# A change to a kernel

A Trainium2 kernel in raw Bass. Each change is traced through the code before it is run; then its result is given, and at the end why.

## The inputs

From the reference program:

~~~python
D_MODEL = 2048
BATCH = 1
SEQ = 256
DEPTH = 1
CONV_WIDTH = D_MODEL // 2
CONV_K = 3
HEAD_DIM = 128
ATTN_WIDTH = D_MODEL // 2
N_HEADS = ATTN_WIDTH // HEAD_DIM
D_FF = 4 * D_MODEL
BLOCK_Q = 128
EPS = 1e-6
SPLIT_SIZES = (CONV_WIDTH, CONV_WIDTH, CONV_WIDTH,
               ATTN_WIDTH, ATTN_WIDTH, ATTN_WIDTH,
               N_HEADS, D_MODEL, D_MODEL)
IN_COLS = sum(SPLIT_SIZES)
SPLIT_POINTS = tuple(int(v) for v in np.cumsum(SPLIT_SIZES)[:-1])
ATTN_WIDTH_2 = D_MODEL // 2
ATTN_HEAD_DIM = 128
N_ATTN_HEADS = ATTN_WIDTH_2 // ATTN_HEAD_DIM
SSM_WIDTH = D_MODEL - ATTN_WIDTH_2
SSM_HEAD_DIM = 64
N_SSM_HEADS = SSM_WIDTH // SSM_HEAD_DIM
N_SSM_GROUPS = 2
SSM_HEADS_PER_GROUP = N_SSM_HEADS // N_SSM_GROUPS
D_STATE = 128
SSM_CONV = 4
SSM_CHUNK = 256
SSM_CONV_CH = SSM_WIDTH + 2 * N_SSM_GROUPS * D_STATE
MOBA_BLOCK = 256
MOBA_TOPK = 3
MOBA_Q_CHUNK = 32
REL_BUCKETS = 32
REL_MAX_DIST = 128
FFN_DIM = 5632
FFN_CONV = 3
_drawn_inputs = setup_inputs
def setup_inputs(seed=0):
    out = dict(first_inputs(seed))
    for name, value in second_inputs(seed + 1).items():
        if name != "x":
            out[name + "_2"] = value
    return out
def setup_inputs(seed=0):
    import zlib
    import numpy as np
    out = dict(_drawn_inputs(seed))
    spreads = {}
    factors = {'g_mix': 2.786,
     'b_gate': 8.0,
     'g_mlp': 3.231,
     'g_final': 2.797,
     'b_ada_2': 3.964,
     'norm_mix_g_2': 3.108,
     'rel_bias_2': 3.818,
     'attn_norm_g_2': 5.19,
     'conv_ssm_b_2': 32.357,
     'd_skip_2': 196.433,
     'ssm_norm_g_2': 5.956,
     'norm_ffn_g_2': 3.938,
     'conv_ffn_b_2': 21.662}
    for name, (base, spread) in spreads.items():
        noise = np.random.default_rng([zlib.crc32(name.encode()), seed]).standard_normal(out[name].shape)
        drawn = base * np.exp(spread * noise) if base else spread * noise
        out[name] = __import__('jax').numpy.asarray(drawn.astype(out[name].dtype))
    for name, factor in factors.items():
        out[name] = (out[name] * factor).astype(out[name].dtype)
    return out
~~~

## The kernel

This version passes the check below. Parts that the changes do not touch are left out, as marked.

~~~python
from collections import namedtuple
from contextlib import ExitStack
import numpy as np
import concourse.bass as bass
from concourse import mybir
from concourse.alu_op_type import AluOpType as ALU
F32 = mybir.dt.float32
F32R = mybir.dt.float32r
ACT = mybir.ActivationFunctionType
AX_X = mybir.AxisListType.X
P = 128
T = 256
# ... lines 13 to 18 left out
SSM_HEADS = 16
# ... lines 20 to 42 left out
IDENT_AT, LEOL_AT, SPARE_AT, MASK_AT, FLIP_AT, CONST_N = 0, 128, 512, 768, 1152, 1280
GROUP1 = 2 * FF_BLOCKS
GROUP2 = 2 * FFN_BLOCKS + NC
STREAM = [("gate", 16), ("conv_in", 16), ("conv_mul", 8), ("v", 8), ("qk", 16), ("gate2", 16), ("branch", 16), ("mix", 16),
          ("ff", FF_GROUPS * GROUP1), ("in2", 20), ("heads", 3 * N_HEADS), ("out2", 16),
          ("ffn", FFN_GROUPS * GROUP2)]
PAIR0, _n = {}, 0
for _name, _size in STREAM:
    PAIR0[_name] = _n
    _n += _size // 2
ADA0 = {"gate": 0, "conv_in": 10, "v": 26, "qk": 32, "mix": 48, "ff": 64}
NORMS = ["n1", "n2", "n3", "n3b", "ng0", "ng1", "na", "n4", "n5"]
NTH = {_name: _i + 1 for _i, _name in enumerate(NORMS)}
CHUNKS = {"h%d" % (_i + 1): NC * _i for _i in range(4)}
HEAD_SLOTS = 3 * N_HEADS
TAPS = {"conv_mul": 0, "in2_conv": 24, "up": 24 + 3 * CONV_CH}
# ... lines 59 to 65 stand in the diff
        ctx.enter_context(nc.sbuf_tensor("arena", [P, NC * 2 * T + Z_BLOCKS * T + 8], F32))
        placed = {}
        def sb(name, shape, dt=F32):
            placed[name] = (nc.sbuf_base + 31) // 32 * 32
            return ctx.enter_context(nc.sbuf_tensor(name, shape, dt))
        def rounded(name, shape, over, at):
            return nc.alloc_sbuf_tensor_at(name, shape, F32R, offset=placed[over] + 4 * at)
        sems = {}
        def sem(name):
            if name not in sems:
                sems[name] = ctx.enter_context(nc.semaphore(name.replace(".", "_")))
            return sems[name]
        U = nc.alloc_sbuf_tensor_at("U", [P, NC, 2 * T], F32R, offset=base)
        G = nc.alloc_sbuf_tensor_at("G", [P, NC, 2, T], F32, offset=base)
        Z = nc.alloc_sbuf_tensor_at("Z", [P, Z_BLOCKS, T], F32, offset=base + NC * 2 * T * 4)
# ... lines 81 to 87 left out
        c_rows = [Z[:, 40:44, :].rearrange("p a t -> p (a t)"), Z[:, 32:36, :].rearrange("p a t -> p (a t)")]
        vec = sb("vec", [P, VEC_N])
        con = sb("con", [P, CONST_N])
        ones = sb("ones", [P, P])
# ... lines 92 to 94 left out
        scratch = sb("scratch", [P, 3072])
        small = sb("small", [P, 496])
# ... lines 97 to 104 left out
        wf_raw = scratch[:, 2816:2944].rearrange("p (k n) -> p k n", k=NC)
        wdt_raw = scratch[:, 2560:2816].rearrange("p (k n) -> p k n", k=NC)
        rel = sb("rel", [REL_BUCKETS + 1, 8])
        relhot = Z[0:REL_BUCKETS + 1, 36:38, :].rearrange("p a t -> p (a t)")[:, 0:REL_W]
        relrow = Z[0:8, 38:40, :].rearrange("p a t -> p (a t)")[:, 0:REL_W]
        bank = [ctx.enter_context(nc.psum_tensor(f"bank{i}", [P, 512], F32)) for i in range(8)]
        std = bank[4][:, T:2 * T]
        ident = con[:, IDENT_AT:IDENT_AT + P]
        LEOL = con[:, LEOL_AT:LEOL_AT + 384]
        LEO, LE = LEOL[:, 0:256], LEOL[:, 0:128]
        GT = con[:, SPARE_AT + P:SPARE_AT + 2 * P]
# ... lines 116 to 118 left out
        def V(name, i=0, n=1):
            return vec[:, bass.ds(VEC_AT[name] + i, n)]
        def work(i):
            return scratch[:, i * T:(i + 1) * T]
        half = [work(0), work(1)]
        total = [work(2), work(3)]
        gate_total = [work(2), work(6)]
        wide = [work(4), work(5)]
        narrow_rows = scratch[0:32, 1024:1536]
        conv = [work(6), work(7)]
        half2 = [work(8), work(9)]
        sig = [work(10), work(11)]
        c_sigs = [scratch[:, 1024:2048], scratch[:, 2048:3072]]
        adaf = ada_w[:, :, :].rearrange("p a b -> p (a b)")
# ... lines 133 to 150 stand in the diff
        ssg = work(9)
        R_group, ss_group = [R2, work(9)], [work(2), work(3)]
        bank_of_sum = {"n3b": 7, "ng0": 3, "ng1": 5}
        def flat(ap):
            return ap.rearrange("p a t -> p (a t)")
        def zb(i, n=1):
            return flat(Z[:, bass.ds(i, n), :])
        def xb(i, n=1):
            return flat(X[:, bass.ds(i, n), :])
        def ob(buf, i, part):
            return flat(buf[:, bass.ds(i, 1), part * T:(part + 1) * T])
        block = ctx.enter_context(nc.Block())
        def piece(sp, pair, s, tiles, tile_pair, first=False):
            if not first:
                sp.wait_ge(sem("w_split"), 4 * pair + s + 1)
            cols = tiles.shape[2]
            lo, up = (0, PIECE) if s % 2 == 0 else (PIECE, cols)
            if cols < 2 * PIECE:
                cut = (cols // P + 1) // 2 * P
                lo, up = (0, cut) if s % 2 == 0 else (cut, cols)
            src = tiles[bass.ds(2 * tile_pair + s // 2, 1), :, lo:up].rearrange("a p c -> (a p) c")
# ... lines 172 to 176 left out
        def cast_high0(act, A, slot):
            act.wait_ge(sem("w_landed%d" % slot), 16)
            A(w_hi[:, slot, :], w_raw[:, slot, :], ACT.Copy).then_inc(sem("w_high"), 1)
        def load_c_row(engine, n):
            engine.dma_start(c_rows[n], bass.AP(t["c_row"].tensor, n * ADA_K, [[0, P], [1, ADA_K]]))\
                .then_inc(sem("c_landed"), 16)
        def ssm_y(dve, STT, j):
            dve.wait_ge(sem("ssm.out"), 2 * j + 2)
            STT(zb(2 * j), zb(2 * j), V("d_skip", j), bank[5][:, 0:256], ALU.mult, ALU.add)\
                .then_inc(sem("ssm.y"), 1)
        @block.sync
        def _(sp):
# ... lines 189 to 216 left out
            for n, (m, size) in enumerate(OUT_PARTS):
                sp.wait_ge(sem("final.out"), n + 1)
                sp.dma_start(t["out"][:, m:m + size, :], Z[:, m:m + size, :]).then_inc(sem("out_stored"), 16)
            sp.wait_ge(sem("out_stored"), 16 * len(OUT_PARTS))
        @block.tensor
        def _(pe):
            def mm(out, lhsT, rhs, start, stop):
                return nc.tensor.matmul(out, lhsT, rhs, start=start, stop=stop, skip_group_check=True)
# ... lines 225 to 273 left out
            def sum_squares(name, source=None):
# ... lines 275 to 282 left out
                mm(out[:, 0:T], ones[:, :], squares, True, True).then_inc(sem("norm.summed"), 1)
# ... lines 284 to 287 left out
            for b in range(2):
                last = mm(bank[6][:, b:b + 1], ss[:, b * P:(b + 1) * P], ones[:, 0:1], b == 0, True)
# ... lines 290 to 292 left out
            def narrow(w, rows, nth):
                pe.wait_ge(sem("wn_split"), nth)
                for k in range(NC):
                    last = mm(bank[5][0:rows, :], w[:, k, :], H[:, k, :], k == 0, k == NC - 1)
                last.then_inc(sem("soft.rows"), 1)
            def turn_narrow(heads, nth):
                pe.wait_ge(sem("soft.copied"), nth)
                pe.wait_ge(sem("sel_ready"), 2)
                sel = small[0:2 * heads, SEL_AT[heads]:SEL_AT[heads] + heads]
# ... lines 302 to 312 left out
            mm(bank[5][0:40, 0:128], log_cols[:, 0, :], LE, True, False)
            mm(bank[5][0:40, 128:384], log_cols[:, 0, :], LEO, False, False)
            mm(bank[5][0:40, 256:384], log_cols[:, 1, :], LE, False, True).then_inc(sem("f.summed"), 1)
# ... lines 316 to 319 left out
            def attention(name, tl, k_step, k0, v0, fill, out_sem, out0, ahead):
                def scores(h):
# ... lines 322 to 325 left out
                    q, k = tl.qs[h % 2], zb(k0 + k_step * h)
# ... lines 327 to 337 left out
                def turn_probs(h):
# ... lines 339 to 341 left out
                    for b in range(3):
                        last = nc.tensor.transpose(bank[6][:, b * P:(b + 1) * P], tl.prob[h % 2][:, b * P:(b + 1) * P], ident)
                    last.then_inc(sem(name + ".p_turned"), 1)
                def mix(h):
# ... lines 346 to 349 left out
                    mm(bank[7][:, 0:256], tl.vtok[h % 2][:, 0:128], tl.probT[h % 2][:, 0:256], True, False)
                    mm(bank[7][:, 128:256], tl.vtok[h % 2][:, 128:256], tl.probT[h % 2][:, 256:384], False, True)\
# ... lines 352 to 363 left out
            pe.wait_ge(sem("f.rows"), 1)
# ... lines 365 to 387 left out
            pe.wait_ge(sem("rel_ones"), 1)
            mm(bank[6][0:8, 0:REL_W], rel[:, :], relhot, True, True).then_inc(sem("rel_made"), 1)
            keep_warm(9)
            sum_squares("n3")
            sum_squares("n3b", "ff")
            keep_warm(14)
            def turn_channels(n):
                b, q = n // 2, n % 2
                if n == 0:
                    pe.wait_ge(sem("in2_conv.out"), 8)
                    pe.wait_ge(sem("ssm.steps"), 2)
                if n >= 2:
                    pe.wait_ge(sem("xdt_ready"), n - 1)
                for j in range(4):
# ... lines 402 to 407 stand in the diff
            narrow(wdt, 32, 2)
            pair_of_units(PAIR0["in2"] + 6, H, NC)
            turn_narrow(16, 2)
            pair_of_units(PAIR0["in2"] + 7, H, NC)
# ... lines 412 to 417 stand in the diff
            def scores(h):
                pe.wait_ge(sem("at2.q"), h + 1)
                pe.wait_ge(sem("at2.k"), h + 1)
                if h:
                    pe.wait_ge(sem("at2.exps"), 2 * h)
                q, k = at2.qs[h % 2], zb(36 + h % 2)
                mm(bank[2][:, 0:128], q[:, 0:128], k[:, 0:128], True, False)
                mm(bank[2][:, 128:384], q[:, 128:256], k, False, False)
                pe.wait_ge(sem("relb_landed%d" % (h % 2)), 16 * (h // 2 + 1))
                mm(bank[2][:, 0:128], flip, relb[h % 2][:, 128:256], False, False)
                mm(bank[2][:, 128:384], flip, relb[h % 2], False, True).then_inc(sem("at2.scores"), 1)
            def turn(h):
                pe.wait_ge(sem("at2.v"), h + 1)
                if h:
# ... lines 432 to 443 left out
                for b in range(3):
                    last = nc.tensor.transpose(bank[6][:, b * P:(b + 1) * P], at2.prob[h % 2][:, b * P:(b + 1) * P], ident)
                last.then_inc(sem("at2.p_turned"), 1)
            def mix(h):
                pe.wait_ge(sem("at2.v_copied"), h + 1)
                pe.wait_ge(sem("at2.p_copied"), h + 1)
                if h:
                    pe.wait_ge(sem("at2.out"), 2 * h)
                mm(bank[7][:, 0:256], at2.vtok[h % 2][:, 0:128], at2.probT[h % 2][:, 0:256], True, False)
                mm(bank[7][:, 128:256], at2.vtok[h % 2][:, 128:256], at2.probT[h % 2][:, 256:384], False, True)\
                    .then_inc(sem("at2.mixed"), 1)
            def state_products():
                pe.wait_ge(sem("in2_conv.out"), CONV_CH)
                pe.wait_ge(sem("rel_made"), 1)
                for grp in range(2):
# ... lines 459 to 471 stand in the diff
                if h == 0:
                    pe.wait_ge(sem("xdt_ready"), 4)
                elif h % 2 == 0:
                    pe.wait_ge(sem("ssm.y"), j)
                o = bank[5][rows:rows + 64, 0:256]
                o2 = bank[5][rows:rows + 64, 128:256]
                w = ssm_w[h % 2]
                mm(o, xd[:, h * 64:(h + 1) * 64], w[:, 0:256], True, False)
                mm(o2, xd[:, 1024 + h * 64:1024 + (h + 1) * 64], w[:, 256:384], False, True).then_inc(sem("ssm.out"), 1)
            def head_slot(i):
                h, what = i // 3, i % 3
                between = None
                if what == 2:
                    between = lambda: scores(h)
                elif what == 0 and i:
                    between = lambda: turn(h - 1)
                unit(PAIR0["heads"] + i // 2, i % 2, H, NC, between=between)
                if what == 0 and i:
                    mix(h - 1)
                if i == 0:
# ... lines 492 to 499 stand in the diff
            for i in range(HEAD_SLOTS):
                head_slot(i)
            def half_unit(pair, slot, half, first=0, end=FIRST_CHUNKS):
                if first == 0:
                    pe.wait_ge(sem("w_split"), CREDIT + 4 * pair + slot + 1)
                for c in range(first, end):
                    k = 8 * half + c
                    if slot == 0:
                        pe.wait_ge(sem("out2.operand"), k + 1)
                    lhs = slice(c * P, (c + 1) * P)
                    start, stop = k == 0, k == NC - 1
                    if c % 2 == 0:
                        mm(bank[slot][:, :], w_hi[:, slot, lhs], B[:, k, :], start, False)
                        last = mm(bank[slot][:, T:2 * T], w_lo[:, slot, lhs], B[:, k, 0:T], False, stop)
# ... lines 514 to 579 left out
        def _(act):
            A = nc.scalar.activation
            def cast_high(pair, par, h):
# ... lines 583 to 585 left out
                A(w_hi[:, slot, :], w_raw[:, slot, :], ACT.Copy).then_inc(sem("w_high"), 1)
            def load_sqrt():
                A(small[:, 16:17], epsb[:, 0:1], ACT.Sqrt)
            def load_sigmoid():
                A(small[:, 16:17], V("g_mix"), ACT.Sigmoid)
            def load_ada(chunk, slot):
                act.wait_ge(sem("ada_acc"), chunk)
                act.dma_start(ada_w[:, slot, :], t["w_ada"][bass.ds(chunk, 1)].rearrange("a p c -> (a p) c"))\
                    .then_inc(sem("ada_landed%d" % slot), 16)
            def take_half(pair, par, scale=1.0, slot=None):
# ... lines 596 to 598 left out
                A(half[par], src[:, T:2 * T], ACT.Copy, scale=scale).then_inc(sem("halves"), 1)
# ... lines 600 to 609 left out
            def first_chunks(i):
                act.wait_ge(sem("x_landed%d" % i), 16)
                for k in range(4 * i, 4 * i + 4):
                    A(H[:, k, 0:T], X[:, k, :], ACT.Copy, scale=V("g_mix", k)).then_inc(sem("h_high"), 1)
# ... lines 614 to 641 left out
            A(small[:, 0:2], bank[6][:, 0:2], ACT.Sqrt, bias=epsb[:, 0:1], scale=1.0 / D).then_inc(sem("n1.stdtok"), 1)
# ... lines 643 to 648 left out
            A(wf[:, :, 0:8], wf_raw, ACT.Copy).then_inc(sem("wn_high"), 1)
# ... lines 650 to 654 left out
            def copy_narrow(rows, nth):
                act.wait_ge(sem("soft.rows"), nth)
                A(narrow_rows[0:rows, :], bank[5][0:rows, :], ACT.Copy).then_inc(sem("soft.copied"), 1)
            copy_narrow(16, 1)
            act.wait_ge(sem("wdt_landed"), 16)
            A(wdt[:, :, 0:16], wdt_raw, ACT.Copy).then_inc(sem("wn_high"), 1)
            for i in range(2):
                for par in range(2):
                    plain(PAIR0["conv_in"] + i, par, ADA0["conv_in"] + 2 * i + par)
                    if 2 * i + par == 2:
                        act.wait_ge(sem("soft.nabs"), 1)
                        A(small[:, 64:80], small[:, 80:96], ACT.Exp).then_inc(sem("soft.exp"), 1)
                        act.wait_ge(sem("soft.exp"), 1)
                        A(small[:, 96:112], small[:, 64:80], ACT.Ln, bias=1.0).then_inc(sem("soft.ln"), 1)
            act.wait_ge(sem("con_landed"), 32)
            act.wait_ge(sem("sel_ready"), 4)
            A(ident_r[:, :], ident, ACT.Copy).then_inc(sem("con_rounded"), 1)
            A(MASK_r[:, :], MASK, ACT.Copy).then_inc(sem("con_rounded"), 1)
# ... lines 673 to 676 left out
            A(decay_rows[:, :], bank[5][0:40, 0:384], ACT.Copy).then_inc(sem("f.rows_high"), 1)
            with act.Fori(0, 4) as i:
                for par in range(2):
# ... lines 680 to 682 left out
                    A(ob(B, 2 * i + par, 0), wide[par], ACT.Copy).then_inc(sem("conv_mul.high"), 1)
# ... lines 684 to 691 left out
            def attention(name, tl, q0, q_step, fill, ahead):
                def scale_q(h):
                    if h >= 2:
                        act.wait_ge(sem(name + ".scores"), h - 1)
                    A(tl.qs[h % 2], zb(q0 + q_step * h), ACT.Copy, scale=HEAD_SCALE).then_inc(sem(name + ".q_scaled"), 1)
                def copy_values(h):
# ... lines 698 to 700 left out
                    A(tl.vtok[h % 2], bank[4 + h % 2][:, 0:256], ACT.Copy).then_inc(sem(name + ".v_copied"), 1)
                def exps(h):
# ... lines 703 to 705 left out
                    for b, (lo, up) in enumerate(((0, 128), (128, 384))):
                        c = 128 + 2 * h + b
                        A(tl.prob[h % 2][:, lo:up], bank[2 + h % 2][:, lo:up], ACT.Exp, bias=small[:, c:c + 1],
                          accum_out=small[:, c + 16:c + 17]).then_inc(sem(name + ".exps"), 1)
                def copy_probs(h):
# ... lines 711 to 713 left out
                    A(tl.probT[h % 2], bank[6][:, 0:384], ACT.Copy).then_inc(sem(name + ".p_copied"), 1)
                def high(h):
                    act.wait_ge(sem(name + ".mixed"), h + 1)
                    A(ob(B, 8 + h, 0), bank[7][:, 0:256], ACT.Copy).then_inc(sem(name + ".high"), 1)
# ... lines 718 to 748 left out
            with act.Fori(0, 8) as i:
                for par in range(2):
                    pair, m = PAIR0["branch"] + i, 2 * i + par
                    act.wait_ge(sem("branch.gated"), 2 * m + 2)
                    A(sig[par], flat(G[:, bass.ds(m, 1), 0, :]), ACT.Sigmoid, bias=V("b_gate", m)).then_inc(sem("gates_open"), 1)
                    A(wide[par], flat(G[:, bass.ds(m, 1), 1, :]), ACT.Sigmoid, bias=V("b_gate", 16 + m)).then_inc(sem("gates_open"), 1)
                    act.wait_ge(sem("piece_used"), CREDIT + 4 * pair + 2 * par + 2)
                    A(half[par], bank[par][:, T:2 * T], ACT.Copy).then_inc(sem("halves_b"), 1)
                    A(half2[par], bank[2 + par][:, T:2 * T], ACT.Copy).then_inc(sem("halves_b"), 1)
# ... lines 758 to 761 left out
                    A(ob(U, m, 0), conv[par], ACT.Copy).then_inc(sem("merged_high"), 1)
            c_sigmoid(1)
            with act.Fori(0, 8) as i:
                for par in range(2):
# ... lines 766 to 770 left out
                    A(ob(H, m, 0), xb(m), ACT.Copy, scale=V("g_mlp", m)).then_inc(sem("h_high"), 1)
# ... lines 772 to 820 left out
                if between:
                    between()
                conv_sigmoid(i, 0)
                plain(PAIR0["in2"] + i, 1, cast_ahead=cast_ahead)
                act.wait_ge(sem("in2.z_raw"), i + 1)
                A(sig[1], zb(2 * i + 1), ACT.Sigmoid).then_inc(sem("z_sig"), 1)
            def soft_steps():
                A(small[:, 480:496], V("a_log", 0, 16), ACT.Exp).then_inc(sem("a_exp"), 1)
                act.wait_ge(sem("soft.nabs"), 2)
                A(small[:, 224:256], small[:, 256:288], ACT.Exp).then_inc(sem("soft.exp"), 1)
                act.wait_ge(sem("soft.exp"), 2)
                A(small[:, 288:320], small[:, 224:256], ACT.Ln, bias=1.0).then_inc(sem("soft.ln"), 1)
            channels_and_gate(0, cast_ahead=True)
            with act.Fori(1, 6) as i:
                channels_and_gate(i)
# ... lines 836 to 844 stand in the diff
                    act.wait_ge(sem("at2.p_turned"), h - 1)
                for b, (lo, up) in enumerate(((0, 128), (128, 384))):
                    c = 128 + 2 * h + b
                    A(at2.prob[h % 2][:, lo:up], bank[2][:, lo:up], ACT.Exp, bias=small[:, c:c + 1],
                      accum_out=small[:, c + 16:c + 17]).then_inc(sem("at2.exps"), 1)
            def copy_values(h):
                act.wait_ge(sem("at2.v_turned"), h + 1)
                if h >= 2:
                    act.wait_ge(sem("at2.mixed"), h - 1)
                A(at2.vtok[h % 2], bank[4][:, 0:256], ACT.Copy).then_inc(sem("at2.v_copied"), 1)
            def copy_probs(h):
                act.wait_ge(sem("at2.p_turned"), h + 1)
                A(at2.probT[h % 2], bank[6][:, 0:384], ACT.Copy).then_inc(sem("at2.p_copied"), 1)
            def take_out(h):
                act.wait_ge(sem("at2.mixed"), h + 1)
                if h >= 2:
                    act.wait_ge(sem("na.ss"), h - 1)
# ... lines 862 to 871 stand in the diff
                    act.wait_ge(sem("norm.squares"), NTH["ng0"])
                A(Z[:, 40:44, :], Z[:, 8 * grp:8 * grp + 8:2, :], ACT.Square).then_inc(sem("ssm.squared"), 1)
            def ssm_high(k):
                act.wait_ge(sem("ssm.normed"), k + 1)
                A(ob(B, k, 0), work(4 + k % 4), ACT.Copy).then_inc(sem("out2.high"), 1)
            def head_slot(i):
                h, what = i // 3, i % 3
                if what == 2:
                    exps(h)
                elif what == 0 and i:
                    copy_values(h - 1)
                    copy_probs(h - 1)
                plain(PAIR0["heads"] + i // 2, i % 2, scale=HEAD_SCALE if what == 0 else 1.0)
                if i < SSM_HEADS:
# ... lines 886 to 898 left out
            def attn_high(h):
                act.wait_ge(sem("attn.normed"), h + 1)
                A(ob(B, 8 + h, 0), attn_out[:, h, :], ACT.Copy).then_inc(sem("out2.high"), 1)
# ... lines 902 to 914 left out
            def gated_unit(name, pair, par, m, block, gate, squares, ahead=True, last=False, first=False, slot=None):
                if last or first:
                    cast_high(pair + 1, par, 0)
                take_half(pair, par, mod[:, bass.ds(gate + block, 1)], slot)
# ... lines 919 to 925 left out
                if squares:
                    act.wait_ge(sem(name + ".x"), m + 1)
                    A(wide[par], xb(block), ACT.Square).then_inc(sem(name + ".squared"), 1)
                    if name == "down":
                        A(zb(block), xb(block), ACT.Copy, scale=V("g_out", block)).then_inc(sem("down.gained"), 1)
# ... lines 931 to 943 left out
            def ffn_group(g, final):
                pair = PAIR0["ffn"] + 19 * g
                load_sigmoid()
                def up(i, cast_ahead=False):
# ... lines 948 to 959 left out
                    A(ob(U, i, 0), wide[0], ACT.Copy).then_inc(sem("u_high"), 1)
# ... lines 961 to 979 left out
        def _(dve):
            v = nc.vector
            TT, STT, TS = v.tensor_tensor, v.scalar_tensor_tensor, v.tensor_scalar
# ... lines 983 to 987 left out
            def split_low(pair, par, h):
                slot = 2 * par + h
                dve.wait_ge(sem("w_high"), 4 * pair + slot + 1)
                TT(w_lo[:, slot, :], w_raw[:, slot, :], w_hi[:, slot, :].bitcast(F32), ALU.subtract)\
                    .then_inc(sem("w_split"), 1)
            def add_halves(pair, par, out):
                dve.wait_ge(sem("halves"), units_with_half(pair, par))
                TT(out, bank[par][:, 0:T], half[par], ALU.add).then_inc(sem("bank_read"), 1)
# ... lines 996 to 1000 left out
            def add_ada(chunk, row, par):
                dve.wait_ge(sem("ada_landed%d" % par), turn_value(chunk, par))
                STT(ada_w[:, par, :], ada_w[:, par, :], 1.0, c_rows[row], ALU.mult, ALU.mult,
                    accum_out=ada_sum[:, bass.ds(chunk, 1)]).then_inc(sem("ada_acc"), 1)
# ... lines 1005 to 1016 left out
            v.memset(ones[:, :], 1.0).then_inc(sem("ones_ready"), 1)
# ... lines 1018 to 1023 left out
            def first_low(i):
                dve.wait_ge(sem("w_high"), i + 1)
                TT(w_lo[:, i, :], w_raw[:, i, :], w_hi[:, i, :].bitcast(F32), ALU.subtract).then_inc(sem("w_split"), 1)
            for i in range(4):
                for k in range(4 * i, 4 * i + 4):
                    dve.wait_ge(sem("h_high"), k + 1)
                    STT(H[:, k, T:2 * T], X[:, k, :], V("g_mix", k), H[:, k, 0:T].bitcast(F32), ALU.mult, ALU.subtract)\
# ... lines 1031 to 1047 left out
            def add_squares(n, size, other):
                dve.wait_ge(sem("x_squares"), n)
                link(TT(zb(0, size), zb(0, size), zb(other, size), ALU.add))
# ... lines 1051 to 1057 left out
            TT(ss[:, :], zb(0), zb(1), ALU.add).then_inc(sem("norm.squares"), 1)
# ... lines 1059 to 1070 left out
            link(v.reciprocal(small[:, 2:4], small[:, 0:2]))
            dve.wait_ge(sem("wn_high"), 1)
            TT(wf[:, :, 8:16], wf_raw, wf[:, :, 0:8].bitcast(F32), ALU.subtract).then_inc(sem("wn_split"), 1)
            silu_row(0)
            with dve.Fori(0, 5) as i:
                for par in range(2):
                    plain_normed("gate", PAIR0["gate"] + 3 + i, par, flat(G[:, bass.ds(i + 3, 1), par, :]),
                                 ADA0["gate"] + 2 * i + par)
            y, nabs, l = small[:, 48:64], small[:, 80:96], small[:, 96:112]
            logf = small[:, 112:128]
# ... lines 1081 to 1085 left out
            for heads in (8, 16):
                at = SEL_AT[heads]
                TT(small[0:2 * heads, at:at + heads], ident[0:2 * heads, 0:heads], ident[0:2 * heads, heads:2 * heads], ALU.add)\
# ... lines 1089 to 1092 left out
            TT(wdt[:, :, 16:32], wdt_raw, wdt[:, :, 0:16].bitcast(F32), ALU.subtract).then_inc(sem("wn_split"), 1)
# ... lines 1094 to 1096 left out
            for b in range(2):
                s = slice(8 * b, 8 * b + 8)
                link(STT(y[:, s], bank[4][:, s], small[:, 2 + b:3 + b], V("b_f", 0, 8), ALU.mult, ALU.add))
# ... lines 1100 to 1103 left out
            link(STT(logf, y, 0.0, l, ALU.min, ALU.subtract))
# ... lines 1105 to 1111 left out
            TT(decay_rows[32:40, :], bank[5][32:40, 0:384], decay_rows[32:40, :].bitcast(F32), ALU.subtract)\
                .then_inc(sem("f.rows"), 1)
            with dve.Fori(0, 4) as i:
                for par in range(2):
# ... lines 1116 to 1124 left out
                    STT(conv[par][:, 1:T], u[:, 0:T - 1], V("conv_w", 8 + m), conv[par][:, 1:T], ALU.mult, ALU.add)\
                        .then_inc(sem("tap"), 1)
                    dve.wait_ge(sem("tap"), 3 * m + 2)
                    STT(conv[par][:, 2:T], u[:, 0:T - 2], V("conv_w", m), conv[par][:, 2:T], ALU.mult, ALU.add)\
# ... lines 1129 to 1133 left out
                    TT(ob(B, m, 1), wide[par], ob(B, m, 0).bitcast(F32), ALU.subtract).then_inc(sem("branch.operand"), 1)
# ... lines 1135 to 1144 left out
            def attention(name, tl, fill, out_sem):
                def maxes(h):
                    dve.wait_ge(sem(name + ".scores"), h + 1)
                    for b, (lo, up) in enumerate(((0, 128), (128, 384))):
                        c = 128 + 2 * h + b
                        v.tensor_reduce(small[:, c:c + 1], bank[2 + h % 2][:, lo:up], AX_X, ALU.max, negate=True)\
                            .then_inc(sem(name + ".maxes"), 1)
                def normalise(h):
                    dve.wait_ge(sem(name + ".exps"), 2 * h + 2)
                    c = 144 + 2 * h
                    link(v.reciprocal(small[:, c + 16:c + 18], small[:, c:c + 2]))
                    for b, (lo, up) in enumerate(((0, 128), (128, 384))):
                        TS(tl.prob[h % 2][:, lo:up], tl.prob[h % 2][:, lo:up], small[:, c + 16 + b:c + 17 + b], None, ALU.mult)\
                            .then_inc(sem(name + ".probs"), 1)
                def finish(h):
                    dve.wait_ge(sem(name + ".high"), h + 1)
                    TT(ob(B, 8 + h, 1), bank[7][:, 0:256], ob(B, 8 + h, 0).bitcast(F32), ALU.subtract)\
# ... lines 1162 to 1177 left out
            with dve.Fori(0, 8) as i:
                for par in range(2):
                    pair, m = PAIR0["branch"] + i, 2 * i + par
                    dve.wait_ge(sem("halves_b"), 2 * m + 2)
                    TT(total[par], bank[par][:, 0:T], half[par], ALU.add).then_inc(sem("branch.sum"), 1)
                    TT(conv[par], bank[2 + par][:, 0:T], half2[par], ALU.add).then_inc(sem("bank_read"), 1)
# ... lines 1184 to 1190 left out
                    TT(conv[par], total[par], conv[par], ALU.add).then_inc(sem("merge"), 1)
                    split_low(pair + 1, par, 1)
                    dve.wait_ge(sem("merged_high"), m + 1)
                    TT(ob(U, m, 1), conv[par], ob(U, m, 0).bitcast(F32), ALU.subtract).then_inc(sem("merged"), 1)
# ... lines 1195 to 1199 left out
            def add_square(name, par, local):
                dve.wait_ge(sem(name + ".squared"), local + 1)
                dve.wait_ge(sem(name + ".ss"), local + 1)
                TT(ss[:, :], ss[:, :], wide[par], ALU.add).then_inc(sem(name + ".ss"), 1)
# ... lines 1204 to 1208 left out
            with dve.Fori(0, 8) as i:
                for par in range(2):
# ... lines 1211 to 1214 left out
                    TT(xb(m), xb(m), total[par], ALU.add).then_inc(sem("mix.x"), 1)
# ... lines 1216 to 1219 left out
                    STT(ob(H, m, 1), xb(m), V("g_mlp", m), ob(H, m, 0).bitcast(F32), ALU.mult, ALU.subtract)\
# ... lines 1221 to 1224 left out
            def ff_group(g, final):
                pair = PAIR0["ff"] + 16 * g
                with dve.Fori(0, 8) as i:
                    for par in range(2):
# ... lines 1229 to 1236 left out
                        TT(ob(U, u, 1), conv[par], ob(U, u, 0).bitcast(F32), ALU.subtract).then_inc(sem("ff.u_ready"), 1)
# ... lines 1238 to 1240 left out
                def second(i, par, last=False):
# ... lines 1242 to 1250 left out
                    TT(xb(u), xb(u), total[par], ALU.add).then_inc(sem("ff.x"), 1)
# ... lines 1252 to 1255 left out
                    if final:
# ... lines 1257 to 1259 left out
                        TT(ssg, ssg, conv[par], ALU.add).then_inc(sem("ff.ssg"), 1)
# ... lines 1261 to 1263 left out
                if final:
# ... lines 1265 to 1268 left out
                    STT(ssg, ss[:, :], EPS, ssg, ALU.mult, ALU.add).then_inc(sem("norm.squares"), 1)
# ... lines 1270 to 1272 left out
            link(TT(mod[:, :], ada_sum[:, 0:ADA_BLOCKS], ada_sum[:, ADA_BLOCKS:2 * ADA_BLOCKS], ALU.add))
            link(TT(mod[:, :], mod[:, :], V("b_ada", 0, ADA_BLOCKS), ALU.add))
            link(STT(g1[:, :], mod[:, 16:32], 1.0, V("g_mix2", 0, 16), ALU.add, ALU.mult))
# ... lines 1276 to 1279 left out
            def modulated(gain, shift, chunks, normed):
                for k in range(NC):
                    STT(zb(16 + k), xb(k), gain[:, k:k + 1], R[:, :], ALU.mult, ALU.mult).then_inc(sem("normed"), 1)
                for k in range(NC):
                    dve.wait_ge(sem("h_high"), chunks + k + 1)
                    dve.wait_ge(sem("normed"), normed + k + 1)
                    STT(H[:, k, T:2 * T], zb(16 + k), mod[:, shift + k:shift + k + 1], H[:, k, 0:T].bitcast(F32),
                        ALU.add, ALU.subtract).then_inc(sem("h_ready"), 1)
# ... lines 1288 to 1291 left out
            link(STT(g2[:, :], mod[:, 64:80], 1.0, V("g_ffn", 0, 16), ALU.add, ALU.mult))
            def evacuate(pair, par, out, split_ahead=False, scale=None):
# ... lines 1294 to 1296 left out
                if scale is None:
                    last = TT(out, bank[par][:, 0:T], half[par], ALU.add)
                else:
                    last = STT(out, bank[par][:, 0:T], scale, half[par], ALU.mult, ALU.add)
# ... lines 1301 to 1304 left out
            def conv_unit(pair, par, m, out, split_ahead=False):
# ... lines 1306 to 1308 left out
                TS(conv[par], u, V("ssm_w", 36 + m), V("ssm_b", m), ALU.mult, ALU.add).then_inc(sem("tap"), 1)
                for d in range(1, 4):
                    dve.wait_ge(sem("tap"), TAPS["in2_conv"] + 3 * m + d)
                    step = STT(conv[par][:, d:T], u[:, 0:T - d], V("ssm_w", 36 - 12 * d + m), conv[par][:, d:T],
                               ALU.mult, ALU.add)
                    step.then_inc(sem("tap" if d < 3 else "in2_conv.conv"), 1)
# ... lines 1315 to 1338 left out
            y, nabs, l = small[:, 320:352], small[:, 256:288], small[:, 288:320]
            dt, dta = small[:, 352:384], small[:, 384:416]
            channels_and_gate(6)
            dve.wait_ge(sem("soft.logits"), 2)
            for b in range(2):
                s = slice(16 * b, 16 * b + 16)
                link(TT(y[:, s], bank[4][:, s], V("dt_bias", 0, 16), ALU.add))
            STT(nabs, y, -1.0, y, ALU.mult, ALU.min).then_inc(sem("soft.nabs"), 1)
            channels_and_gate(7)
            dve.wait_ge(sem("soft.ln"), 2)
            link(STT(dt, y, 0.0, l, ALU.max, ALU.add))
            dve.wait_ge(sem("a_exp"), 1)
            for b in range(2):
                s = slice(16 * b, 16 * b + 16)
                STT(dta[:, s], dt[:, s], -1.0, small[:, 480:496], ALU.mult, ALU.mult).then_inc(sem("ssm.steps"), 1)
            for m in range(8, CONV_CH):
                conv_unit(PAIR0["in2"] + m // 2 + 4, m % 2, m, zb(24 + m))
# ... lines 1356 to 1361 stand in the diff
                for b, (lo, up) in enumerate(((0, 128), (128, 384))):
                    c = 128 + 2 * h + b
                    v.tensor_reduce(small[:, c:c + 1], bank[2][:, lo:up], AX_X, ALU.max, negate=True)\
                        .then_inc(sem("at2.maxes"), 1)
            def normalise(h):
                dve.wait_ge(sem("at2.exps"), 2 * h + 2)
                c = 144 + 2 * h
                link(v.reciprocal(small[:, c + 16:c + 18], small[:, c:c + 2]))
                for b, (lo, up) in enumerate(((0, 128), (128, 384))):
                    TS(at2.prob[h % 2][:, lo:up], at2.prob[h % 2][:, lo:up], small[:, c + 16 + b:c + 17 + b], None, ALU.mult)\
                        .then_inc(sem("at2.probs"), 1)
            def add_attn(h):
                dve.wait_ge(sem("at2.out"), 2 * h + 1)
                if h:
                    dve.wait_ge(sem("na.ss"), h)
                    TT(ss[:, :], ss[:, :], sig[h % 2], ALU.add).then_inc(sem("na.ss"), 1)
                else:
                    v.tensor_copy(ss[:, :], sig[0]).then_inc(sem("na.ss"), 1)
            def ssm_weights(h):
                dve.wait_ge(sem("ssm.exp"), h + 1)
                if h >= 2:
                    dve.wait_ge(sem("ssm.out"), h - 1)
                TT(ssm_w[h % 2], ssm_e[h % 2], cbm[h // 8], ALU.mult).then_inc(sem("ssm.weights"), 1)
            def ssm_gate(j):
                ssm_y(dve, STT, j)
                dve.wait_ge(sem("ssm.y"), j + 1)
                TT(zb(2 * j), zb(2 * j), zb(2 * j + 1), ALU.mult).then_inc(sem("ssm.gated"), 1)
            def group_squares(grp):
                dve.wait_ge(sem("ssm.squared"), grp + 1)
                v.tensor_reduce(ss_group[grp], Z[:, 40:44, :].rearrange("p c t -> p t c"), AX_X, ALU.add)\
                    .then_inc(sem("norm.squares"), 1)
            def ssm_normed(k):
                if k >= 4:
                    dve.wait_ge(sem("out2.operand"), k - 3)
                STT(work(4 + k % 4), zb(2 * k), V("g_ssm", k), R_group[k // 4], ALU.mult, ALU.mult)\
                    .then_inc(sem("ssm.normed"), 1)
            def ssm_low(k):
                dve.wait_ge(sem("out2.high"), k + 1)
                TT(ob(B, k, 1), work(4 + k % 4), ob(B, k, 0).bitcast(F32), ALU.subtract).then_inc(sem("out2.operand"), 1)
            def head_slot(i):
# ... lines 1402 to 1414 left out
                out = (at2.qs[h % 2], zb(36 + h % 2), zb(38 + h % 2))[what]
# ... lines 1416 to 1424 left out
                if i < SSM_HEADS:
# ... lines 1426 to 1440 left out
            def attn_low(h, n):
                dve.wait_ge(sem("out2.high"), 8 + h + n)
                TT(B[:, 8 + h:8 + h + n, T:2 * T], attn_out[:, h:h + n, :], B[:, 8 + h:8 + h + n, 0:T].bitcast(F32), ALU.subtract)\
# ... lines 1444 to 1460 left out
            def gated(name, pair, par, m, block, gate, squares, ahead=True, last=False, first=False, slot=None):
# ... lines 1462 to 1466 left out
                STT(total[par], src[:, 0:T], mod[:, bass.ds(gate + block, 1)], half[par], ALU.mult, ALU.add)\
# ... lines 1468 to 1474 left out
                TT(xb(block), xb(block), total[par], ALU.add).then_inc(sem(name + ".x"), 1)
# ... lines 1476 to 1496 left out
            def ffn_conv(pair, par, m, n):
                dve.wait_ge(sem("bank_read"), n)
                u = total[par]
                TS(conv[par], u, V("ffn_w", 176 + m), V("ffn_b", m), ALU.mult, ALU.add).then_inc(sem("tap"), 1)
                dve.wait_ge(sem("tap"), TAPS["up"] + 2 * m + 1)
                STT(conv[par][:, 1:T], u[:, 0:T - 1], V("ffn_w", 88 + m), conv[par][:, 1:T], ALU.mult, ALU.add)\
                    .then_inc(sem("tap"), 1)
                dve.wait_ge(sem("tap"), TAPS["up"] + 2 * m + 2)
                STT(conv[par][:, 2:T], u[:, 0:T - 2], V("ffn_w", m), conv[par][:, 2:T], ALU.mult, ALU.add)\
                    .then_inc(sem("up.conv"), 1)
            def ffn_group(g, final):
                pair = PAIR0["ffn"] + 19 * g
                def up(i, split_ahead=False):
# ... lines 1510 to 1527 left out
                    TT(ob(U, i, 1), wide[0], ob(U, i, 0).bitcast(F32), ALU.subtract).then_inc(sem("ffn.u_ready"), 1)
# ... lines 1529 to 1544 left out
                ffn_group(g, False)
            ffn_group(FFN_GROUPS - 1, True)
            signal_squares("n5", "down")
            inverse("n5")
            dve.wait_ge(sem("down.gained"), NC)
            for m, size in OUT_PARTS:
                TT(Z[:, m:m + size, :], Z[:, m:m + size, :], R[:, :].unsqueeze(1).to_broadcast([P, size, T]), ALU.mult)\
                    .then_inc(sem("final.out"), 1)
        @block.gpsimd
        def _(pool):
            pool.wait_ge(sem("relrow_ready"), 1)
            pool.dma_start(t["rel_rows"], relrow[:, :]).then_inc(sem("relrow_stored"), 16)
            pool.wait_ge(sem("relrow_stored"), 16)
            def bias_rows(h):
                if h >= 2:
# ... lines 1560 to 1580 stand in the diff
    t_ = np.arange(P)
    ident = np.eye(P)
    le = (t_[:, None] <= t_[None, :]) * 1.0
    gt = (t_[:, None] > t_[None, :]) * 1.0
    one = np.ones((P, P))
    causal = np.where(t_[None, :] <= t_[:, None], 0.0, FAR)
    con = np.concatenate([ident, le, one, le, one, gt, causal, 0 * one, causal, ident[:, ::-1]], 1)
    return np.ascontiguousarray(con.astype(np.float32))
def make_onehot():
    dist = 255 - np.arange(REL_W)
    n = np.maximum(dist, 0)
    exact = REL_BUCKETS // 2
    nf = np.maximum(n, exact).astype(np.float32)
    large = exact + (np.log(nf / np.float32(exact)) / np.float32(np.log(REL_MAX_DIST / exact))
                     * np.float32(REL_BUCKETS - exact)).astype(np.int32)
# ... lines 1596 to 1608 left out
def layout(a):
# ... lines 1610 to 1617 left out
    row = lambda v: np.broadcast_to(v, (P, v.shape[-1]))
    conv2 = a["conv_ffn_w_2"][0]
    out2 = tiles(np.concatenate([a["w_out_2"][0][1024:], a["w_out_2"][0][:1024]]))
    vectors = {
        "g_mix": columns(a["g_mix"]), "g_mlp": columns(a["g_mlp"]), "b_gate": columns(a["b_gate"]),
        "conv_w": np.concatenate([columns(a["conv_w"][0, j]) for j in range(3)], 1),
        "b_f": row(a["b_f"]), "g_final": columns(a["g_final"]),
        "b_ada": columns(a["b_ada_2"]), "g_mix2": columns(a["norm_mix_g_2"]), "g_attn": columns(a["attn_norm_g_2"]),
        "ssm_w": np.concatenate([columns(a["conv_ssm_w_2"][0, j]) for j in range(4)], 1),
        "ssm_b": columns(a["conv_ssm_b_2"]), "dt_bias": row(a["dt_bias_2"]), "a_log": row(a["a_log_2"]),
# ... lines 1628 to 1652 left out
        "w_out2": np.concatenate([out2[0:4, :, 0:1024].reshape(2, 2, P, 1024).transpose(0, 2, 1, 3).reshape(2, P, D),
                                  out2[0:4, :, 1024:].reshape(2, 2, P, 1024).transpose(0, 2, 1, 3).reshape(2, P, D), out2[4:]]),
        "w_up": up,
        "w_down": np.concatenate([tiles(g) for g in down]),
    }
    return {name: np.ascontiguousarray(array) for name, array in arrays.items()}
def kernel(**a):
    import concourse.bacc as bacc
    from concourse.bass_utils import run_bass_kernel_spmd
    arrays = layout(a)
    nc = bacc.Bacc("TRN2", target_bir_lowering=False, num_devices=1)
    t, given = {}, {}
    for name, array in arrays.items():
        given["in_" + name] = array
# ... lines 1667 to 1672 stand in the diff
    return np.ascontiguousarray(out.transpose(2, 1, 0)).reshape(1, T, D)
~~~

## The check

Each version is built for the chip and then run in the instruction-level simulator with its race detector on. The run must end, and the outputs must be finite and agree with the reference within bounds. A version can fail by a data race, a semaphore race, a deadlock, NaN or inf, wrong values, a read of memory that it has not written, or a refusal by the build. The simulator fills memory that was never written with NaN and refuses most reads of bytes that still belong to an earlier tile.

## Change 1, to the kernel above

~~~diff
--- before.py
+++ after.py
@@ -59,7 +59,7 @@
 OUT_PARTS = [(0, 4), (4, 4), (8, 4), (12, 2), (14, 2)]
 Z_BLOCKS = 44
 CREDIT = 4
-Tiles = namedtuple("Tiles", "qs vtok prob probT dec0 dec1")
+Tiles = namedtuple("Tiles", "qs vtok prob probT dec")
 def build(nc, t):
     with ExitStack() as ctx:
         base = (nc.sbuf_base + 31) // 32 * 32
@@ -133,18 +133,20 @@
         def pair_at(area, col, size):
             return [area[:, col:col + size], area[:, col + size:col + 2 * size]]
         at1 = Tiles(qs=pair_at(scratch, 1792, T), vtok=pair_at(adaf, 1280, T), prob=pair_at(adaf, 0, 384),
-                    probT=pair_at(scratch, 768, 384), dec0=None, dec1=None)
+                    probT=pair_at(scratch, 768, 384), dec=None)
         log_cols = scratch[:, 2944:3024].rearrange("p (b n) -> p b n", b=2)
         decay_rows = rounded("decay_rows", [40, 384], "scratch", 2560)
         decay_pick = rounded("decay_pick", [40, 8], "small", 440)
         idle = G[:, :, :, :].rearrange("p a b t -> p (a b t)")
         at2 = Tiles(qs=pair_at(idle, 0, T), vtok=pair_at(idle, 512, T), prob=pair_at(idle, 1024, 384),
-                    probT=pair_at(idle, 1792, 384), dec0=pair_at(idle, 2560, 256), dec1=pair_at(idle, 3072, 128))
+                    probT=pair_at(idle, 1792, 384), dec=pair_at(idle, 2560, 384))
         relb = pair_at(idle, 3328, T)
         ssm_w = pair_at(idle, 3840, 384)
         cbm = pair_at(idle, 4608, 384)
         xd = idle[:, 5376:7424]
         ssm_e = pair_at(idle, 7424, 384)
+        dec_rows = Z[0:SSM_HEADS, 40:42, :].rearrange("p a t -> p (a t)")[:, 0:384]
+        dec_cols = small[:, 64:112].rearrange("p (n h) -> p n h", n=3)
         attn_out = adaf.rearrange("p (h t) -> p h t", h=N_HEADS)
         R2 = work(8)
         R_squared = work(9)
@@ -402,6 +404,13 @@
                     last = nc.tensor.transpose(bank[4 + n % 2][:, j * P:(j + 1) * P],
                                                zb(2 * (4 * q + j))[:, b * P:(b + 1) * P], ident)
                 last.then_inc(sem("xs_turned"), 1)
+            def step_sums():
+                step = [small[:, 384 + 16 * b:400 + 16 * b] for b in range(2)]
+                for b in range(2):
+                    mm(bank[3][0:SSM_HEADS, b * P:(b + 1) * P], step[b], LE, True, True)
+                mm(bank[3][:, 256:272], LE, step[0], True, True)
+                mm(bank[3][:, 272:288], GT, step[0], True, True)
+                mm(bank[3][:, 288:304], LE, step[1], True, True).then_inc(sem("ssm.sums"), 1)
             pair_high_first(PAIR0["in2"], CHUNKS["h3"])
             with pe.Fori(1, 6) as i:
                 pair_of_units(PAIR0["in2"] + i, H, NC)
@@ -412,6 +421,7 @@
             pair_of_units(PAIR0["in2"] + 8, H, NC)
             turn_channels(0)
             turn_channels(1)
+            step_sums()
             pair_of_units(PAIR0["in2"] + 9, H, NC)
             turn_channels(2)
             turn_channels(3)
@@ -459,13 +469,6 @@
                     b_, c_ = zb(32 + grp), zb(34 + grp)
                     mm(bank[6 + grp][:, 0:256], b_[:, 0:128], c_, True, False)
                     mm(bank[6 + grp][:, 256:384], b_[:, 128:256], c_[:, 128:256], False, True).then_inc(sem("cb_ready"), 1)
-            def decays(h):
-                pe.wait_ge(sem("ssm.decay_ready"), 2 * h + 2)
-                if h:
-                    pe.wait_ge(sem("ssm.exp"), h)
-                mm(bank[3][:, 0:256], GT, at2.dec0[h % 2], True, False)
-                mm(bank[3][:, 128:256], ones[:, :], at2.dec1[h % 2], False, False)
-                mm(bank[3][:, 256:384], GT, at2.dec1[h % 2], False, True).then_inc(sem("ssm.decays"), 1)
             def outputs(h):
                 j, rows = h // 2, 64 * (h % 2)
                 pe.wait_ge(sem("ssm.weights"), h + 1)
@@ -492,8 +495,6 @@
                     state_products()
                 if 1 <= i <= SSM_HEADS:
                     outputs(i - 1)
-                if i < SSM_HEADS:
-                    decays(i)
                 if i == 18:
                     sum_squares("ng0")
                     sum_squares("ng1")
@@ -836,9 +837,15 @@
             copy_narrow(32, 2)
             channels_and_gate(6)
             channels_and_gate(7, between=soft_steps)
+            def copy_rows():
+                act.wait_ge(sem("ssm.sums"), 1)
+                A(dec_rows[:, 0:256], bank[3][0:SSM_HEADS, 0:256], ACT.Copy).then_inc(sem("ssm.rows"), 1)
+                A(dec_rows[:, 256:384], bank[3][0:SSM_HEADS, 128:256], ACT.Copy).then_inc(sem("ssm.rows"), 1)
             for m in range(8, CONV_CH):
                 plain(PAIR0["in2"] + m // 2 + 4, m % 2)
                 conv_sigmoid(m, m % 2)
+                if m == 9:
+                    copy_rows()
             def exps(h):
                 act.wait_ge(sem("at2.maxes"), 2 * h + 2)
                 if h >= 2:
@@ -862,10 +869,10 @@
                 A(sig[h % 2], bank[7][:, 0:256], ACT.Square).then_inc(sem("at2.out"), 1)
                 A(attn_out[:, h, :], bank[7][:, 0:256], ACT.Copy, scale=V("g_attn", h)).then_inc(sem("at2.out"), 1)
             def ssm_exp(h):
-                act.wait_ge(sem("ssm.decays"), h + 1)
+                act.wait_ge(sem("ssm.decay_ready"), h + 1)
                 if h >= 2:
                     act.wait_ge(sem("ssm.weights"), h - 1)
-                A(ssm_e[h % 2], bank[3][:, 0:384], ACT.Exp).then_inc(sem("ssm.exp"), 1)
+                A(ssm_e[h % 2], at2.dec[h % 2], ACT.Exp).then_inc(sem("ssm.exp"), 1)
             def ssm_squares(grp):
                 act.wait_ge(sem("ssm.gated"), 4 * grp + 4)
                 if grp:
@@ -1356,6 +1363,9 @@
                 if m % 2:
                     for n in (m - 9, m - 8):
                         turned_channels(n)
+                if m == 9:
+                    dve.wait_ge(sem("ssm.rows"), 2)
+                    v.tensor_copy(dec_cols, bank[3][:, 256:304].rearrange("p (n h) -> p n h", n=3)).then_inc(sem("ssm.cols"), 1)
             dve.wait_ge(sem("relrow_stored"), 16)
             def maxes(h):
                 dve.wait_ge(sem("at2.scores"), h + 1)
@@ -1560,21 +1570,33 @@
                     pool.wait_ge(sem("at2.scores"), h - 1)
                 rows = bass.AP(t["rel_rows"].tensor, h * REL_W, [[1, P], [1, 256]])
                 pool.dma_start(relb[h % 2], rows).then_inc(sem("relb_landed%d" % (h % 2)), 16)
-            def decay_operands(h):
+            def decay_row(h):
                 if h >= 2:
-                    pool.wait_ge(sem("ssm.decays"), h - 1)
-                for out, ones_below, b in ((at2.dec0, LEO, 0), (at2.dec1, LE, 1)):
-                    step = small[:, 384 + 16 * b + h:385 + 16 * b + h]
-                    nc.gpsimd.tensor_scalar(out[h % 2], ones_below, step, None, ALU.mult)\
-                        .then_inc(sem("ssm.decay_ready"), 1)
+                    pool.wait_ge(sem("ssm.exp"), h - 1)
+                row = bass.AP(t["dec_rows"].tensor, h * 384, [[0, P], [1, 384]])
+                pool.dma_start(at2.dec[h % 2], row).then_inc(sem("ssm.row_landed%d" % (h % 2)), 16)
+            def decay_exponents(h):
+                pool.wait_ge(sem("ssm.row_landed%d" % (h % 2)), 16 * (h // 2 + 1))
+                before, behind, later = (dec_cols[:, n, h:h + 1] for n in range(3))
+                tile = at2.dec[h % 2]
+                nc.gpsimd.tensor_scalar(tile[:, 0:128], tile[:, 0:128], before, 0.0, ALU.subtract, ALU.min)
+                nc.gpsimd.tensor_scalar(tile[:, 128:256], tile[:, 128:256], behind, 0.0, ALU.add, ALU.min)
+                nc.gpsimd.tensor_scalar(tile[:, 256:384], tile[:, 256:384], later, 0.0, ALU.subtract, ALU.min)\
+                    .then_inc(sem("ssm.decay_ready"), 1)
             bias_rows(0)
             bias_rows(1)
-            pool.wait_ge(sem("ssm.steps"), 2)
-            decay_operands(0)
-            decay_operands(1)
+            pool.wait_ge(sem("ssm.rows"), 2)
+            pool.dma_start(t["dec_rows"], dec_rows).then_inc(sem("dec_rows_stored"), 16)
+            pool.wait_ge(sem("dec_rows_stored"), 16)
+            decay_row(0)
+            decay_row(1)
+            pool.wait_ge(sem("ssm.cols"), 1)
+            decay_exponents(0)
             for i in range(HEAD_SLOTS):
+                if i + 1 < SSM_HEADS:
+                    decay_exponents(i + 1)
                 if i + 2 < SSM_HEADS:
-                    decay_operands(i + 2)
+                    decay_row(i + 2)
                 if i % 3 == 2 and i // 3 + 2 < N_HEADS:
                     bias_rows(i // 3 + 2)
 def make_constants():
@@ -1667,6 +1689,7 @@
         t[name] = nc.dram_tensor("in_" + name, array.shape, F32, kind="ExternalInput").ap()
     t["out"] = nc.dram_tensor("out_xT", (P, NC, T), F32, kind="ExternalOutput").ap()
     t["rel_rows"] = nc.dram_tensor("rel_rows", (N_HEADS, REL_W), F32, kind="Internal").ap()
+    t["dec_rows"] = nc.dram_tensor("dec_rows", (SSM_HEADS, 384), F32, kind="Internal").ap()
     build(nc, t)
     r = run_bass_kernel_spmd(nc, [given], core_ids=[0])
     out = r.results[0]["out_xT"]
~~~

### Trace

1. Hunks, in order.
   - `Tiles` has one field `dec` instead of `dec0` and `dec1`. `at2.dec` is two 384-column tiles at idle column 2560.
   - New views: `dec_rows` (Z blocks 40:42, 16 partitions, 384 columns) and `dec_cols` (`small` 64:112 as 3 x 16).
   - PE: `step_sums` into bank 3, called after `turn_channels(1)`. `decays` and its call in the head slots go.
   - ACT: `copy_rows` after m == 9. `ssm_exp` now waits `ssm.decay_ready` and reads `at2.dec`.
   - DVE: a copy of bank 3 columns 256:304 to `dec_cols` after m == 9.
   - Pool: a store of `dec_rows`, broadcast loads `decay_row`, in-place `decay_exponents`. A DRAM tensor of (16, 384) is added.

2. Space and shapes. `pair_at(idle, 2560, 384)` covers 2560:2944 and 2944:3328. `relb` begins at 3328, and the old `dec0`/`dec1` covered the same 2560:3328. `dec_rows` is 16 x 512 cut to 384. 48 columns of `small` split into 3 x 16. Nothing grows in SBUF or PSUM.

3. Does the arithmetic still give the old exponents? The constants put LE at 128, ones at 256, LE at 384 and GT at 512 + 128 = 640, with GT[t, s] = 1 for t > s.
   - The old bank 3 held, for key s and query q: the sum of step0 over s < t <= q; then the sum of step0 over t > s plus the sum of step1 over t <= q; then the sum of step1 over s < t <= q.
   - The new rows are `step[b]`.T @ LE, so row b at q is the inclusive cumulative sum C_b(q). `copy_rows` lays out C0, C1, C1.
   - The new columns are C0(s), the sum of step0 over t > s, and C1(s).
   - `decay_exponents` forms min(C0(q)-C0(s), 0), min(C1(q)+tail(s), 0) and min(C1(q)-C1(s), 0).
   - The steps are `dt * -1 * exp(a_log)`, with `dt` built as max(y, 0) + l, so they are negative. For q >= s the difference is not positive and the min changes nothing but rounding. For q < s the min gives 0, where the old empty sum was 0. The values agree; subtracting fp32 cumulative sums costs only small absolute error in the exponent.

4. Are the steps ready when PE reads `small` 384:416? `turn_channels(0)` executes `pe.wait_ge(sem("ssm.steps"), 2)`, and both `dta` writes increment it. `step_sums` comes later on PE, so the read is covered.

5. PSUM flags. All five matmuls use start and stop True. The Trainium skill's PSUM page states that `first_mm` clears has-written bits, not data. No group here accumulates over two matmuls, so clearing bits for neighbouring columns loses nothing. M = 16 writes partitions 0..15 and ACT reads `bank[3][0:SSM_HEADS, ...]`, only written bytes.

6. Do two engines meet in bank 3? PE increments `ssm.sums` on its last matmul. The PSUM page states that matmuls complete in program order, so 1 covers all five. ACT waits it, reads twice and increments `ssm.rows` twice. DVE waits `ssm.rows` at 2 before `v.tensor_copy(dec_cols, ...)`, so ACT and DVE do not read together. The printed later writer is `sum_squares("ng0")` at i == 18. Before it, PE waited `ssm.weights`, which follows `ssm.exp`, `ssm.decay_ready` and Pool's wait on `ssm.cols`. Earlier users, such as the branch reads of `bank[2 + par]`, lie a phase back. The bodies of `pair_of_units` and `keep_warm` are left out.

7. Old contents of the reused bytes. `c_rows[0]` is Z 40:44, used in the ada sums that are consumed into `mod` before in2. The in2 outputs printed go to blocks up to 35; blocks 36:38 hold `relhot` and 38:40 the bias rows. `ssm_squares` later overwrites 40:44, but ACT reaches it through exps that followed Pool's wait `dec_rows_stored` at 16, so the store has read them. In `small`, 64:112 held the first softplus temporaries; the second uses 224:416. The selector blocks cannot sit in 64:112, because those temporaries are written after the selectors and the 16-head selector is still used in in2.

8. Does the ACT/DVE/PE cycle close into a deadlock? PE reaches `step_sums` needing pair 8, `in2_conv.out` 8 and steps 2, all available before ACT or DVE finishes m = 9. ACT at m == 9 has finished `conv_sigmoid`, then waits for that PE work. DVE finishes `conv_unit(9)` and the turns 0 and 1, then waits `ssm.rows`. PE's next printed wait, `xdt_ready` 1, comes from DVE's turn handling, placed before the new wait. No cycle appears.

9. Pool's first trips.
   - The store waits `ssm.rows` 2; Pool waits its full 16; rows 0 and 1 load; `ssm.cols` is waited; exponents 0 run.
   - i = 0: exponents(1) wait `row_landed1` 16; row(2) waits `ssm.exp` 1, which needs only `decay_ready` 1, already issued.
   - i = 2: exponents(3) wait `row_landed1` 32; row(4) waits `ssm.exp` 3. Exp 2 needs `decay_ready` 3, given at i = 1. `bias_rows(2)` follows, while `scores(2)` is in slot 8.
   - i = 13: exponents(14), row(15) waiting exp 14. i = 14: exponents(15), no row(16). Then the bias rows finish. No head lacks its tile.

10. Tile reuse and DMA semaphores. Row h waits exp h-1, so exp(h-2) has finished reading that slot. Each slot has its own `row_landed` semaphore, and its previous landing was waited in `decay_exponents(h - 2)`, so increments of two loads never mix. The DMA page asks for exactly this full-count wait before a dependent read, and the DRAM store is waited likewise.

11. Could ACT read columns 0:256 before Pool has finished them, since only the third `tensor_scalar` increments? The GPSIMD page warns that consecutive Pool instructions are not a barrier between cores. Here, however, each core works through its own 16 partitions, instruction by instruction, and completion of the third needs all eight cores with writes drained. The three ranges are disjoint, so no Pool instruction reads another's output. `decay_ready` at h + 1 therefore covers all three parts.

12. Removed block. `decays` waited `ssm.decay_ready` and `ssm.exp`; the first moved to ACT, and the second guarded bank 3, which is no longer rewritten per head. `ssm_exp` keeps its wait on `ssm.weights` for `ssm_e`. Old waits on `ssm.decays` are all replaced in the diff. Operands are legal: Pool touches SBUF only, its scalars are fp32 [P, 1] plus an immediate, and PSUM is read by ACT and DVE.

13. Forecast: no fault is found. The riskiest new access is ACT's read of `at2.dec`, with two Pool writes lacking their own increment; the third write's `.then_inc(sem("ssm.decay_ready"), 1)` closes it. Remaining doubt lies in left-out uses of bank 3 and Z 40:42 during in2. The version should pass.

Verdict before the run: it passes the check (chance of passing: 84 in 100).

### Result

The version passed the check. It also gave the right result on a Trainium2 chip.

## Why change 1 passed

A near version failed with a data race:

~~~text
PsumBankConflict: PSUM bank conflict (core 0): DVE READ(bank3) and the earlier Activation READ(bank3) both use PSUM bank 3, partitions 0-31, and nothing orders them: the earlier instruction is Activation instruction #1360 and engine DVE is only synchronized with Activation instructions through #1358.
Prior Instruction I-7307 : ACT Activation out=[dt.float32@Z_51_set+10496:[[11264, 16], [1, 128]]] in=[dt.float32@bank3_set+128:[[512, 16], [1, 128]], 0, 1, 0] func=ActivationFunctionType.Copy  update:S[ssm_rows]++1
[cut]
~~~

From that version to this one:

~~~diff
--- before.py
+++ after.py
@@ -1365,5 +1365,5 @@
                         turned_channels(n)
                 if m == 9:
-                    dve.wait_ge(sem("ssm.sums"), 1)
+                    dve.wait_ge(sem("ssm.rows"), 2)
                     v.tensor_copy(dec_cols, bank[3][:, 256:304].rearrange("p (n h) -> p n h", n=3)).then_inc(sem("ssm.cols"), 1)
             dve.wait_ge(sem("relrow_stored"), 16)
~~~

`step_sums` packs two readers' data into PSUM bank 3. The row sums at columns 0:256, partitions 0 to 15, go to ACT in `copy_rows`; the column sums at 256:304 go to DVE. The columns are disjoint, so no value depends on the order of the two reads, yet both touch bank 3 in partitions 0-31. The Trainium skill's PSUM page gives the rule: two engines on one bank and 32-partition quadrant at once raise `PSUM_COLLISION`, reads against reads included.

`dve.wait_ge(sem("ssm.rows"), 2)` keeps them apart. Each ACT copy increments `ssm.rows` once, so 2 means both are complete; they themselves waited for `ssm.sums`, so the matmuls are covered too.

The near version had DVE wait for `ssm.sums` at 1. That orders DVE behind PE and leaves it free beside ACT. The message names the pair: DVE READ(bank3) against ACT instruction #1360, I-7307, whose input `bank3_set+128` is the second copy, `bank[3][0:SSM_HEADS, 128:256]`. DVE was synchronized only through #1358. The simulator and the page agree; the near version on a chip is not run.

Across Pool, `ssm.decay_ready` on the third `tensor_scalar` covers the two before it, and the full-count DMA waits cover the DRAM round trip.

The trace in hindsight. Step 6 decided it: it asked whether two engines meet in bank 3 and closed that with the `ssm.rows` wait, the one line the near version lacks. Recounted: GT at column 640, `ssm.row_landed1` at 32 for head 3, row 4 waiting `ssm.exp` 3, row 15 waiting 14. Step 12 left out the removed Pool wait on `ssm.steps`; it is no longer needed there, since Pool does not read the steps. Step 13 ranked the `at2.dec` read above the bank 3 reads, where the near version in fact broke. Steps 6 and 7 leaned on left-out uses of bank 3 and on the unprinted `SEL_AT`; the run reported no fault from either.

To carry over. When a change packs results for two engines into one PSUM bank, check that a semaphore orders the two reads against each other as well as behind the matmuls; disjoint columns in one bank and quadrant do not separate them.
